# A change to a kernel

A Trainium2 kernel in Tile. Each change is traced through the code before it is run; then its result is given, and at the end why.

## The inputs

From the reference program:

~~~python
D_MODEL = 2048
BATCH = 1
SEQ = 256
DEPTH = 1
A_HEADS = 8
A_HEAD_DIM = 128
A_WIDTH = A_HEADS * A_HEAD_DIM
MOBA_BLOCK = 256
MOBA_TOPK = 3
MOBA_QBLOCK = 64
R_HEADS = 4
R_QK_DIM = 256
R_V_DIM = 512
R_QK_WIDTH = R_HEADS * R_QK_DIM
R_V_WIDTH = R_HEADS * R_V_DIM
R_CHUNK = 256
_FF_RAW = -(-8 * D_MODEL // 3)
D_FF = -(-_FF_RAW // 256) * 256
EPS = 1e-6
SEQ_ALIGN = 256
GLA_HEADS = 4
GLA_DK = 128
GLA_DV = 256
GLA_RANK = 16
GLA_TAU = 16.0
GLA_CHUNK = 64
DIFF_HEADS = 4
DIFF_DQK = 128
DIFF_DV = 2 * DIFF_DQK
Q_BLOCK = 128
D_FF_2 = 5632
CONV_W = 3
GLA_QK = GLA_HEADS * GLA_DK
GLA_V = GLA_HEADS * GLA_DV
DIFF_QK = DIFF_HEADS * 2 * DIFF_DQK
DIFF_V = DIFF_HEADS * DIFF_DV
MIX_WIDTH = GLA_V + DIFF_V
IN_SPLITS = (GLA_QK, GLA_QK, GLA_V, GLA_V, GLA_RANK, DIFF_QK, DIFF_QK, DIFF_V)
IN_COLS = sum(IN_SPLITS)
_drawn_inputs = setup_inputs
def setup_inputs(seed=0):
    out = dict(first_inputs(seed))
    for name, value in second_inputs(seed + 1).items():
        if name != "x":
            out[name + "_2"] = value
    return out
def setup_inputs(seed=0):
    import zlib
    import numpy as np
    out = dict(_drawn_inputs(seed))
    spreads = {}
    factors = {'q_norm': 8.0, 'k_norm': 8.0, 'b_alpha_2': 3.052, 'lambda_q1_2': 8.0, 'conv_b_2': 5.383}
    for name, (base, spread) in spreads.items():
        noise = np.random.default_rng([zlib.crc32(name.encode()), seed]).standard_normal(out[name].shape)
        drawn = base * np.exp(spread * noise) if base else spread * noise
        out[name] = __import__('jax').numpy.asarray(drawn.astype(out[name].dtype))
    for name, factor in factors.items():
        out[name] = (out[name] * factor).astype(out[name].dtype)
    return out
~~~

## The kernel

This version passes the check below. Parts that the changes do not touch are left out, as marked.

~~~python
import math
from collections import deque
from contextlib import ExitStack
import numpy as np
import concourse.bass as bass
import concourse.tile as tile
from concourse import bacc, mybir
from concourse.bass_utils import run_bass_kernel_spmd
F32 = mybir.dt.float32
F32R = mybir.dt.float32r
BF16 = mybir.dt.bfloat16
AF = mybir.ActivationFunctionType
ALU = mybir.AluOpType
AX = mybir.AxisListType
P = 128
S = 256
D = 2048
KT = D // P
EPS = 1e-6
FF = 5632
NG = FF // 512
PARTS = ((0, 6), (6, NG))
A_HEADS = 8
R_HEADS = 4
G_HEADS = 4
D_HEADS = 4
LEVELS = (1, 2, 4, 8, 16, 32, 64)
NEG = -1.0e30
SC128 = 128 ** -0.5
SLOTS = 15
LEAD_DMA = 6
LEAD_SPLIT = 4
RAW_BUFS = 4
PART_BUFS = 5
ACC_BUFS = 4
M_BUFS = 4
class Sched:
    def __init__(self, nc, wpool, parts, room, roomy):
        self.nc, self.wp = nc, wpool
        self.blocks, self.plan = [], []
        for b in parts:
            if not isinstance(b, tuple):
                self.blocks.append(b)
                self.plan.append(("all", len(self.blocks) - 1))
            else:
                self.blocks += b[1:]
                n = len(self.blocks)
                self.plan.append((b[0], n - 2 if b[0] == "left" else n - 1))
        self.room, self.roomy = room, roomy
        self.n_dma = self.n_split = self.pos = 0
        self.raw, self.parts = {}, {}
        self.now = 0
        self.mixed = None
        self.hold = None
        self.timed = deque()
        self.work = (deque(), deque())
        self.pre, self.post = [], []
        self.ended = deque()
    def later(self, n, fn):
        self.timed.append((self.now + n, fn))
    @staticmethod
    def cuts(block, n):
        return [slice(0, n)] if block else [slice(0, n // 2), slice(n // 2, n)]
    def load(self, upto):
        upto = self.plan[min(upto, len(self.plan) - 1)][1]
        while self.n_dma <= upto:
            src = self.blocks[self.n_dma]
            n = src.shape[1]
            raw = self.wp.tile([P, 1024], F32, name="wraw", tag="wraw", bufs=RAW_BUFS)
            for c in self.cuts(self.n_dma, n):
                self.nc.sync.dma_start(raw[:, c], src[:, c])
                if self.n_dma == 0:
                    self.between()
            self.raw[self.n_dma] = raw
            self.n_dma += 1
    def split(self, upto):
        nc = self.nc
        if self.hold is not None:
            upto = min(upto, self.hold)
        while self.n_split <= min(upto, len(self.plan) - 1):
            self.load(self.n_split)
            raw = self.source(self.n_split)
            n = raw.shape[-1]
            if self.n_split in self.roomy:
                both = self.room([P, 2, 1024], F32R, name="wparts")
                hi, lo = both[:, 0], both[:, 1]
            else:
                hi = self.wp.tile([P, 1024], F32R, name="whi", tag="whi", bufs=PART_BUFS)
                lo = self.wp.tile([P, 1024], F32R, name="wlo", tag="wlo", bufs=PART_BUFS)
            for c in self.cuts(self.n_split, n):
                nc.scalar.activation(hi[:, c], raw[:, c], AF.Copy)
                self.sums(self.n_split + 1)
                nc.vector.tensor_tensor(lo[:, c], raw[:, c], hi[:, c].bitcast(F32), op=ALU.subtract)
                if self.n_split == 0:
                    self.between()
            self.parts[self.n_split] = (hi, lo)
            self.n_split += 1
    def source(self, i):
        kind, b = self.plan[i]
        if kind == "all":
            return self.raw.pop(b)
        if kind == "left":
            return self.raw[b]
        if kind == "right":
            self.raw.pop(b - 1)
            return self.raw.pop(b)[:, 512:]
        return self.mixed[:, ("sums1", "sums2").index(kind)]
# ... lines 108 to 114 left out
        tt = self.nc.vector.tensor_tensor
# ... lines 116 to 123 left out
    def advance(self, g):
        where = next(g, None)
        if where == "pre":
            self.pre.append(g)
        elif where == "post":
            self.post.append(g)
    def take(self, n=1):
        pre, self.pre = self.pre, []
        for g in pre:
            self.advance(g)
        last = self.pos + n - 1
        self.load(last + LEAD_DMA if self.hold is None else min(last + LEAD_DMA, self.hold + RAW_BUFS))
        self.split(self.pos + (1 if n > 1 else LEAD_SPLIT - (self.pos < 16)))
        post, self.post = self.post, []
        for g in post:
            self.advance(g)
        got = [self.parts.pop(self.pos + i) for i in range(n)]
        self.pos += n
        return got
    def more(self):
        self.hold += 1
        self.split(self.hold)
        self.load(self.n_split - 1 + RAW_BUFS)
    def end(self, banks, cond, fn, *args):
        self.ended.append((banks, cond, fn, args))
    def drain(self, most=0):
        while self.ended:
            banks, cond, fn, args = self.ended[0]
            if not cond():
                if sum(e[0] for e in self.ended) <= most:
                    return
                if not self.step():
                    assert self.timed
                    self.run_timed()
                continue
            self.ended.popleft()
            g = fn(*args)
            if g is not None:
                self.advance(g)
    def run_timed(self):
        self.now += 1
        due = [f for n, f in self.timed if n <= self.now]
        self.timed = deque((n, f) for n, f in self.timed if n > self.now)
        for f in due:
            f()
    def tick(self):
        self.run_timed()
        self.step()
    def step(self):
        some = False
        for w in self.work:
            while w:
                try:
                    next(w[0])
                    some = True
                    break
                except StopIteration:
                    w.popleft()
        return some
    def flush(self):
        self.drain()
        while self.timed or self.pre or self.post:
            for g in [*self.pre, *self.post]:
                (self.pre if g in self.pre else self.post).remove(g)
                self.advance(g)
            self.run_timed()
def body(ctx, tc, A, out):
    nc = tc.nc
    cst = ctx.enter_context(tc.tile_pool(name="cst", bufs=1))
    big = ctx.enter_context(tc.tile_pool(name="big", bufs=SLOTS))
    wpool = ctx.enter_context(tc.tile_pool(name="wpool", bufs=1))
    tmp = ctx.enter_context(tc.tile_pool(name="tmp", bufs=1))
    ps = ctx.enter_context(tc.tile_pool(name="ps", bufs=1, space=bass.MemoryType.PSUM))
    ctx.enter_context(tc.manual_schedule())
    def slot(shape, dt=F32, name="slot"):
        return big.tile(shape, dt, name=name, tag="T8", bufs=SLOTS)
    def t256(name):
        return tmp.tile([P, S], F32, name=name, tag="u", bufs=6)
    def t384(name):
        return tmp.tile([P, 384], F32, name=name, tag="v", bufs=5)
    def t512(name):
        return tmp.tile([P, 512], F32, name=name, tag="w", bufs=6)
    def small(n, name, bufs=2):
        return tmp.tile([P, n], F32, name=name, tag=name, bufs=bufs)
    def mtile():
        return ps.tile([P, 512], F32, name="m", tag="m", bufs=M_BUFS)
    def acc_tile():
        return ps.tile([P, 512], F32, name="acc", tag="acc", bufs=ACC_BUFS)
    late = []
    def const(name, queue=None):
        src = A[name]
        t = cst.tile(list(src.shape), F32, name="c_" + name, tag="c_" + name)
        if queue is None:
            late.append((t, src))
        else:
            queue.dma_start(t, src)
        return t
    def copy(out, in_, scale=None):
        if scale is None:
            nc.scalar.activation(out, in_, AF.Copy)
        else:
            nc.scalar.activation(out, in_, AF.Identity, scale=scale)
    def tt(out, a, b, op):
        nc.vector.tensor_tensor(out, a, b, op=op)
    def ts(out, a, s, op):
        nc.vector.tensor_scalar(out, a, s, None, op0=op)
    def stt(out, a, s, b, op0, op1):
        nc.vector.scalar_tensor_tensor(out, a, s, b, op0=op0, op1=op1)
    def split(hi, lo, src, scale=None):
        copy(hi, src, scale)
        if scale is None:
            tt(lo, src, hi.bitcast(F32), ALU.subtract)
        else:
            stt(lo, src, scale, hi.bitcast(F32), ALU.mult, ALU.subtract)
    def halves(dst, src, scale=None):
        split(dst[:, 0], dst[:, 1], src, scale)
    def highs_lows(parts):
        highs(parts)
        lows(parts)
    def highs(parts):
        for dst, src, scale in parts:
            copy(dst[:, 0], src, scale)
    def lows(parts):
        for dst, src, scale in parts:
            stt(dst[:, 1], src, scale, dst[:, 0].bitcast(F32), ALU.mult, ALU.subtract)
    def total(out, acc):
        t = tmp.tile([P, S], F32, name="t", tag="t", bufs=2)
        copy(t, acc[:, S:])
        tt(out, acc[:, :S], t, ALU.add)
    def pairs(ap, n=2):
        return ap.rearrange("p (a b) -> p a b", a=n)
    xin = [slot([P, 8, S], name="xin") for _ in range(2)]
# ... lines 256 to 260 left out
    ones = cst.tile([P, P], F32, name="ones")
    nc.vector.memset(ones, 1.0)
    warm = cst.tile([P, 1], F32, name="warm")
    nc.scalar.activation(warm, ones[:, 0:1], AF.Square)
    neghalf = cst.tile([P, 32], F32, name="neghalf")
    nc.vector.memset(neghalf, -0.5)
    junk = cst.tile([P, 512], BF16, name="junk")
    tasks = []
    roomy = set()
    def yes():
        return True
    def chunks(nk, per):
        return [list(range(k, min(k + per, nk))) for k in range(0, nk, per)]
    def T(arr, f, rhs, evac, when=yes):
        Ts([(arr, f)], rhs, [evac], when)
    def Ts(of, rhs, evacs, when=yes):
        ks = chunks(KT, 8)
        blks = [arr[f, :, c[0] * P:(c[-1] + 1) * P] for c in ks for arr, f in of]
        tasks.append(("T", blks, (ks, rhs, evacs, when)))
    def V(arr, g, lhs, evac, cs=range(KT // 2), when=yes):
        blks = [arr[g, c].rearrange("p a b -> p (a b)") for c in cs]
        tasks.append(("V", blks, ([(2 * c, 2 * c + 1) for c in cs], lhs, evac, when)))
    def by_tile(arr, g, lhs, evac_tile, hooks, cs=range(KT // 2)):
        blks = [arr[g, c].rearrange("p a b -> p (a b)") for c in cs]
        n = sum(len(t[1]) for t in tasks)
        roomy.update(range(n + 4, n + len(blks)))
        tasks.append(("B", blks, ([(2 * c, 2 * c + 1) for c in cs], lhs, evac_tile, hooks)))
    def W(arr, order, lhs, evac, evac_tile, hooks):
        order = list(order)
        blks = [arr[h, n] for h in range(2) for n in range(len(order) // 4)]
        n = sum(len(t[1]) for t in tasks)
        roomy.update(range(n + len(order) // 4, n + len(blks)))
        tasks.append(("W", blks, (order, lhs, evac, evac_tile, hooks)))
    def pair_blocks(arr, a, b, order):
        blks = []
        for c, seven in order:
            left, right = [arr[g, c].rearrange("p a b -> p (a b)") for g in (a, b)]
            blks += [("left", left, right), ("sums1",), ("sums2",), ("right",)] if seven else [left, right]
        return blks
    def pairs_of_groups(arr, of, order, lhs, comb, gate, done, first):
        blks = [b for x, y in of for b in pair_blocks(arr, x, y, order)]
        tasks.append(("S", blks, (len(of), order, lhs, comb, gate, done, first)))
    def C(fn):
        tasks.append(("C", [], fn))
    st = {}
    class Norm:
        def __init__(self, name, n, dim=D):
            self.name, self.n, self.dim = name, n, dim
            self.ready = False
            self.part = cst.tile([P, 2, n], F32, name="p_" + name)
            self.r = cst.tile([P, 2], F32, name="r_" + name)
        def feed(self, src, k, i, out=None):
            n = src.shape[-1]
            nc.scalar.activation(junk[:, :n] if out is None else out, src, AF.Square,
                                 accum_out=self.part[:, k, i:i + 1])
        def close(self, k=None):
            ms = small(2, "ms")
            if k is None:
                nc.vector.tensor_reduce(ms, self.part, axis=AX.X, op=ALU.add)
                root(self.r, ms, self.dim)
            else:
                nc.vector.tensor_reduce(ms[:, :1], self.part[:, k], axis=AX.X, op=ALU.add)
                root(self.r[:, k:k + 1], ms[:, :1], self.dim)
        def spread(self):
            m = bcast(self.r)
            self.bc = tmp.tile([P, S], F32, name="rbc", tag="rbc", bufs=1)
            copy(self.bc, m[:, :S])
            self.ready = True
    def root(out, ms, dim):
        nc.vector.tensor_scalar(ms, ms, 1.0 / dim, EPS, op0=ALU.mult, op1=ALU.add)
        nc.gpsimd.tensor_tensor(out, ms, neghalf[:, :ms.shape[-1]], op=ALU.pow)
    nx, n1, n2, nm, n3, nf = [Norm(n, c) for n, c in (("x", 1), ("x1", 4), ("x2", 4), ("m", 4), ("x3", 4), ("f", 5))]
    def bcast(col2):
        m = mtile()
        for k in range(2):
            nc.tensor.transpose(m[:, k * P:(k + 1) * P], col2[:, k:k + 1].to_broadcast([P, P]), ident)
        return m
    def new_h(key, n=4):
        st[key] = [None] * n
        st[("due", key)] = deque()
    def h_tile(key, f):
        if st[key][f // 4] is None:
            st[key][f // 4] = slot([P, 4, 2, S], F32R, name=key)
        return st[key][f // 4][:, f % 4]
    def make(key, f):
        due = st[("due", key)]
        while due and due[0][0] <= f:
            due.popleft()[1]()
    def step_of(key, f, fn, wait):
        entry = (f, fn)
        due = st[("due", key)]
        due.append(entry)
        def run():
            while any(e is entry for e in due):
                due.popleft()[1]()
        q.later(wait, run)
    def rhs_of(key, ahead=3):
        def rhs(k):
            make(key, k + ahead)
            return st[key][k // 4][:, k % 4]
        return rhs
    def turn(m, srcs, j, n=2):
        for i in range(n):
            for k, src in enumerate(srcs):
                nc.tensor.transpose(m[:, (i * len(srcs) + k) * P:][:, :P], src[:, (n * j + i) * P:][:, :P], ident)
    def turned(key, f0, srcs, use=None, then=None, gain=None, wait=2, comb=()):
        def part(j):
            def fn():
                m = mtile()
                turn(m, srcs, j)
                f = f0 + 2 * j
                if use is not None:
                    use(f, m)
                    return
                h_tile(key, f)
                dst = st[key][f // 4][:, f % 4:f % 4 + 2]
                if gain is None:
                    split(dst[:, :, 0], dst[:, :, 1], pairs(m))
                else:
                    highs_lows([(dst[:, i], m[:, cols(i, S)], gain(f + i)) for i in range(2)])
                if f // 2 in comb:
                    combine(key, comb.index(f // 2), m, [gain(f + i) for i in range(2)])
            return fn
        for j in range(2):
            step_of(key, f0 + 2 * j, part(j), wait + j)
            if then is not None:
                step_of(key, f0 + 2 * j, lambda f=f0 + 2 * j: then(f), wait + j + 1)
    def cols(g, n=512):
        return slice(g * n, (g + 1) * n)
    def combine(key, i, m, gain):
        y, s = t512("y"), t512("s4")
        for n in range(2):
            copy(y[:, cols(n, S)], m[:, cols(n, S)], gain[n])
        a11, a21, a12, a22 = [y[:, cols(n, P)] for n in range(4)]
        s1, s2, s3, s4 = [s[:, cols(n, P)] for n in range(4)]
        tt(s1, a21, a22, ALU.add)
        tt(s2, s1, a11, ALU.subtract)
        tt(s3, a11, a21, ALU.subtract)
        tt(s4, a12, s2, ALU.subtract)
        if i % 2 == 0:
            st.setdefault(("comb", key), []).append(slot([P, 2, 2, 512], F32R, name="comb"))
        halves(st[("comb", key)][i // 2][:, i % 2], s)
    def comb_of(key):
        return lambda i, n: st[("comb", key)][i // 2][:, i % 2, :, cols(n, P)]
    hx1 = rhs_of("hx1")
    def alloc(key, shape, n=None, dt=F32):
        def fn():
            st[key] = slot(shape, dt, name=key) if n is None else [slot(shape, dt, name=key) for _ in range(n)]
        C(fn)
    st["qks"] = None
    def qk_evac(key, f, base):
        def evac(acc):
            y = st[key][:, f]
            total(y, acc)
            yield "post"
            sq = tmp.tile([P, S], F32, name="sq", tag="sq", bufs=2)
            nc.scalar.activation(sq, y, AF.Square)
            def stats():
                if st["qks"] is None:
                    st["qks"] = mtile()
                for k in range(2):
                    c = base + 2 * f + k
                    nc.tensor.matmul(st["qks"][:, c:c + 1], sq[:, k * P:(k + 1) * P], ones[:, 0:1],
                                     start=True, stop=True)
            q.later(1, stats)
        return evac
    def raw_evac(key, f):
        return lambda acc: total(st[key][:, f], acc)
    def v_evac(key, g, norm):
        def evac(accs):
            for k in range(2):
                copy(st[key][:, k, cols(g)], accs[k], norm.r[:, k:k + 1])
            yield "pre"
            yield "pre"
            st[(key, g)] = True
        return evac
# ... lines 437 to 499 left out
    def transpose_rows(p):
        m = mtile()
        nc.tensor.transpose(m[:, :P], p[:, :P], ident)
        nc.tensor.transpose(m[:, P:S], p[:, P:S], ident)
        nc.tensor.transpose(m[:, S:384], p[:, S:384], ident)
        pt = t384("pt")
        copy(pt, m[:, :384])
        return pt
# ... lines 508 to 515 left out
        def evac(accs):
            if g % 2 == 0:
                st[f"vr{g // 2}"] = slot([P, 2, 2, 512], name="vr")
            dst = st[f"vr{g // 2}"][:, g % 2]
            for k in range(2):
                sm = small(1, "vsum", 4)
                nc.scalar.activation(dst[:, k], accs[k], AF.Identity, scale=nx.r[:, k:k + 1], accum_out=sm)
                mean = small(1, "vmean", 4)
                ts(mean, sm, 1.0 / 512, ALU.mult)
                ts(dst[:, k], dst[:, k], mean, ALU.subtract)
            yield "pre"
            yield "pre"
            st[("vr", g)] = True
        return evac
    zr = cst.tile([P, R_HEADS, 2], F32, name="zr")
# ... lines 531 to 572 left out
    def gr_evac(g):
        def evac(accs):
            sg = []
            for k in range(2):
                sg.append(t512("sg"))
                nc.scalar.activation(sg[k], accs[k], AF.Silu, scale=nx.r[:, k:k + 1])
            yield "pre"
            for k in range(2):
                stt(sg[k], st["z"][k][:, cols(g)], zr[:, g, k:k + 1], sg[k], ALU.mult, ALU.mult)
            turned("orr", 4 * g, sg, wait=1)
        return evac
    C(lambda: new_h("orr"))
    for g in range(4):
        V(A["w_gr"], g, hx1, gr_evac(g), when=lambda g=g: ("z", g) in st)
    def gate_evac(key, func, n):
        def evac(accs):
            st[key] = [t512("gate") for _ in range(2)]
            for k in range(2):
                nc.scalar.activation(st[key][k], accs[k], func, scale=n.r[:, k:k + 1])
        return evac
    def attn_out(accs):
        for k in range(2):
            tt(st["sa"][k], accs[k], st["sa"][k], ALU.mult)
    def ret_out(g):
        def evac(accs):
            sa, sr = st.pop("sa"), st.pop("sr")
            for k in range(2):
                tt(sr[k], accs[k], sr[k], ALU.mult)
                tt(sr[k], sr[k], sa[k], ALU.add)
            turned("mg", 4 * g, sr)
        return evac
# ... lines 604 to 609 left out
    def load_x1():
        st["x1"] = [slot([P, D], name="x1") for _ in range(2)]
        for k in range(2):
            nc.gpsimd.dma_start(st["x1"][k], A["x_rows"][k])
        new_h("hx2")
    def row_add(key, g, norm, gain, comb=()):
        def evac(accs):
            xs = [st["x1"][k][:, cols(g)] for k in range(2)]
            for k in range(2):
                tt(xs[k], accs[k], xs[k], ALU.add)
            if norm is None:
                return
            yield "pre"
            for k in range(2):
                norm.feed(xs[k], k, g)
            turned(key, 4 * g, xs, gain=lambda f: gains[gain][:, f:f + 1], wait=1, comb=comb)
            if g == 3:
                q.later(1, norm.close)
        return evac
    SEVEN = (0, 1, 2)
    ORDER = [(3, False), (0, True), (4, False), (1, True), (5, False), (2, True), (6, False), (7, False)]
    C(load_x1)
    for g in range(4):
        V(A["w_out"], g, rhs_of("mg"), row_add("hx2", g, n1, "norm_ffn", SEVEN))
    for a, b in PARTS:
        C(lambda n=b - a: new_h("act", n))
        pairs_of_groups(A["w_f1"], [(j, NG + j) for j in range(a, b)], ORDER, rhs_of("hx2"), comb_of("hx2"), n1, "act",
                        (b - a) % 2)
        if a:
            C(lambda: new_h("hx3"))
        for g in range(4):
            V(A["w_f1o"], g, lambda k, a=a: rhs_of("act")(k - 4 * a),
              row_add("hx3", g, n2 if a else None, "attn_pre_norm_2"), cs=range(2 * a, 2 * b))
    C(lambda: q.later(4, n2.spread))
    hx3 = rhs_of("hx3")
    def scaled_evac(key, f, n):
        def evac(acc):
            y = st[key][:, f]
            total(y, acc)
            tt(y, y, n.bc, ALU.mult)
        return evac
    def ga_evac(acc):
        g = t256("gaT")
        total(g, acc)
        tt(g, g, n2.bc, ALU.mult)
        nc.vector.memset(g[32:33, :], 1.0)
        st["gaT"] = g
        q.work[0].append(gla_scores())
    mk = cst.tile([P, 8, P], BF16, name="mk")
    def gla_scores():
# ... lines 660 to 678 left out
        nc.scalar.activation(e, e, AF.Exp, scale=-1.0)
# ... lines 680 to 693 left out
        for h in range(G_HEADS):
            qT, kT = st["gqk"][:, h], st["gqk"][:, 4 + h]
            hs = slice(h * P, (h + 1) * P)
            E = slot([P, 8, S], name="E")
# ... lines 698 to 747 left out
    def gqk_done():
        st["gqk_done"] = True
# ... lines 750 to 799 left out
    def rows_of(pt, v, h):
        m = mtile()
        c = slice(h * S, (h + 1) * S)
        nc.tensor.matmul(m[:, :S], pt[:, :P], v[:, 0, c], start=True, stop=True)
        nc.tensor.matmul(m[:, S:], pt[:, P:S], v[:, 0, c], start=True, stop=False)
        nc.tensor.matmul(m[:, S:], pt[:, S:], v[:, 1, c], start=False, stop=True)
        return m
    def row_stats(m, out, scale=1.0):
        ss = small(2, "ss")
        for k in range(2):
            nc.scalar.activation(junk[:, :S], m[:, cols(k, S)], AF.Square, accum_out=ss[:, k:k + 1])
        yield
        root(out, ss, 256 / scale)
# ... lines 813 to 829 left out
    def dqk_evac(h, i):
        def evac(acc):
            if h % 2 == 0 and i == 0:
                st.setdefault("dqk", []).append(slot([P, 8, S], name="dqk"))
            y = st["dqk"][h // 2][:, 4 * (h % 2) + i]
            total(y, acc)
            if i >= 2:
                tt(y, y, n2.bc, ALU.mult)
            if i == 3:
                yield "post"
                st[("dqk", h)] = True
        return evac
# ... lines 842 to 849 left out
    def gg_evac(g):
        def evac(accs):
            th = [t512("th") for _ in range(2)]
            for k in range(2):
                nc.scalar.activation(th[k], accs[k], AF.Tanh, scale=st["hr"][:, k:k + 1])
            yield "pre"
            for k in range(2):
                stt(th[k], th[k], 1.0, accs[k], ALU.add, ALU.mult)
                for i in range(2):
                    h = 2 * g + i
                    stt(th[k][:, cols(i, S)], th[k][:, cols(i, S)], zr[:, h, k:k + 1], st["og"][:, k, cols(h, S)],
                        ALU.mult, ALU.mult)
            turned("og_hl", 4 * g, th, gain=lambda f: gains["gla_norm_2"][:, f % 2:f % 2 + 1], wait=1)
        return evac
    C(lambda: new_h("og_hl", 2))
    for g in range(2):
        V(A["w_gg"], g, hx3, gg_evac(g), when=lambda g=g: ("og", 2 * g + 1) in st)
    def all_mixed():
        q.drain()
        while "ob_done" not in st:
            assert q.step() or "ob_done" in st
        st["mm"] = [slot([P, D], name="mm") for _ in range(2)]
        st["post"] = slot([P, D], name="post")
        nc.gpsimd.dma_start(st["post"], A["attn_post_norm_2"])
        new_h("hx4")
    C(all_mixed)
    og_hl = rhs_of("og_hl")
    def mixed(k):
        return og_hl(k) if k < 8 else st["ob"][k // 4 - 2][:, k % 4]
    def mix_part(acc, k, i, c):
        nm.feed(acc, k, i)
        tt(st["mm"][k][:, c], acc, st["post"][:, c], ALU.mult)
    def wo2_evac(g):
        def evac(accs):
            for k in range(2):
                mix_part(accs[k], k, g, cols(g))
        return evac
    MIX = [4, 5, 6, 7, 0, 1, 2, 3]
    for g in range(3):
        V(A["w_o_2"], g, mixed, wo2_evac(g), cs=MIX)
    def wo2_tile(k, acc):
        mix_part(acc, k, 3, cols(3))
        nm.close(k)
    def x4_row(k, g):
        x, y = [st[n][k][:, cols(g)] for n in ("x1", "mm")]
        stt(x, y, nm.r[:, k:k + 1], x, ALU.mult, ALU.add)
    def x4_feed(k, g):
        n3.feed(st["x1"][k][:, cols(g)], k, g)
    def x4_turn(k, g):
        m = mtile()
        turn(m, [st["x1"][k][:, cols(g)]], 0, 4)
        parts = [(h_tile("hx4", f)[:, :, cols(k, P)], m[:, cols(f - 4 * g, P)], gains["ffn_pre_norm_2"][:, f:f + 1])
                 for f in range(4 * g, 4 * g + 4)]
        highs(parts)
        st[("low", k, g)] = parts
    def x4_low(k, g):
        lows(st.pop(("low", k, g)))
# ... lines 907 to 911 left out
    x4_hooks = {
        (0, 0): [(x4_turn, 0, 3)], (0, 1): [(x4_low, 0, 3)], (0, 2): [(x4_row, 1, 0)],
        (0, 3): [(x4_turn, 1, 0), (x4_row, 1, 1)], (0, 4): [(x4_low, 1, 0), (x4_turn, 1, 1)],
        (0, 5): [(x4_row, 1, 2), (x4_low, 1, 1)], (0, 6): [(x4_turn, 1, 2), (x4_row, 1, 3)],
        (0, 7): [(x4_low, 1, 2), (x4_turn, 1, 3)], (1, 0): [(x4_low, 1, 3), more],
        (1, 1): [more, (x4_feed, 0, 0), (x4_feed, 0, 1)], (1, 2): [more, (x4_feed, 0, 2), (x4_feed, 0, 3)],
        (1, 3): [more, (x4_feed, 1, 0), (x4_feed, 1, 1)], (1, 4): [more, (x4_feed, 1, 2), (x4_feed, 1, 3)],
        (1, 6): [n3.close]}
    cw, cb = gains["conv_w_2"], gains["conv_b_2"]
    def scaled(name, accs, n):
        y = [t512(name) for _ in range(2)]
        for k in range(2):
            copy(y[k], accs[k], n.r[:, k:k + 1])
        return y
    def conv(f0):
        def use(f, m):
            c = t512("cv")
            st[("cv", f)] = c
            f += f0
            for i in range(2):
                nc.scalar.activation(c[:, cols(i, S)], m[:, cols(i, S)], AF.Identity,
                                     scale=cw[:, 2, f + i:f + i + 1], bias=cb[:, f + i:f + i + 1])
            for i in range(2):
                y, x = c[:, cols(i, S)], m[:, cols(i, S)]
                stt(y[:, 1:], x[:, :S - 1], cw[:, 1, f + i:f + i + 1], y[:, 1:], ALU.mult, ALU.add)
                stt(y[:, 2:], x[:, :S - 2], cw[:, 0, f + i:f + i + 1], y[:, 2:], ALU.mult, ALU.add)
        return use
    def gelu(f):
        c = st[("cv", f)]
        nc.scalar.activation(c, c, AF.Gelu_apprx_tanh)
    def gated(f, m):
        make("conv", f)
        c = st[("cv", f)]
        tt(c, m, c, ALU.mult)
    def act_split(f):
        h_tile("act", f)
        dst = st["act"][f // 4][:, f % 4:f % 4 + 2]
        split(dst[:, :, 0], dst[:, :, 1], pairs(st.pop(("cv", f))))
    def f2_evac(key, j, use, then):
        def evac(accs):
            turned(key, 4 * j, scaled("ab", accs, n3), use, then)
        return evac
    st["first"] = []
    def first_tile(k, acc):
        st["first"].append(acc)
        if k:
            q.end(2, yes, f2_evac("conv", 0, conv(0), gelu), st["first"])
    def f_out(g, part):
        def evac(accs):
            for k in range(2):
                y = st["ff"][k][:, cols(g)]
                if part == 0:
                    copy(y, accs[k])
                else:
                    out_sum(accs[k], k, g, cols(g))
            if part:
                yield "pre"
                for k in range(2):
                    out_gain(k, cols(g))
        return evac
    def out_sum(acc, k, i, c):
        y = st["ff"][k][:, c]
        tt(y, acc, y, ALU.add)
        nf.feed(y, k, i)
    def out_gain(k, c):
        y = st["ff"][k][:, c]
        tt(y, y, st["post"][:, c], ALU.mult)
    def f_last(accs):
        for k in range(2):
            out_sum(accs[k][:, :S], k, 3, cols(6, S))
        for k in range(2):
            out_gain(k, cols(6, S))
    def out_row(k, g):
        x, y = [st[n][k][:, cols(g)] for n in ("x1", "ff")]
        stt(y, y, nf.r[:, k:k + 1], x, ALU.mult, ALU.add)
        nc.sync.dma_start(out[k][:, cols(g)], y)
    def f_tile(k, acc):
        out_sum(acc[:, :S], k, 4, cols(7, S))
        nf.close(k)
        out_gain(k, cols(7, S))
        if k:
            for g in range(4):
                out_row(k, g)
    hx4 = lambda k: st["hx4"][k // 4][:, k % 4]
    def act_row(k):
        return st["act"][k // 4][:, k % 4]
    def start_ff():
        st["ff"] = [slot([P, D], name="ff") for _ in range(2)]
        st["post"] = slot([P, D], name="post")
        nc.gpsimd.dma_start(st["post"], A["ffn_post_norm_2"])
    for a, b in PARTS:
        C(lambda n=b - a: (new_h("act", n), new_h("conv", 0)))
        for j in range(a, b):
            if j:
                V(A["w_f2"], j, hx4, f2_evac("conv", j - a, conv(4 * a), gelu))
            else:
                by_tile(A["w_f2"], 0, hx4, first_tile, x4_hooks)
            V(A["w_f2"], NG + j, hx4, f2_evac("act", j - a, gated, act_split))
        if a == 0:
            C(start_ff)
        for g in range(4 if a == 0 else 3):
            V(A["w_f2o"], g, lambda k, a=a: rhs_of("act", 5)(k - 4 * a), f_out(g, a), cs=range(2 * a, 2 * b))
    W(A["w_f2os"], range(4 * PARTS[1][0], 4 * NG), lambda k: act_row(k - 4 * PARTS[1][0]), f_last, f_tile,
      {(1, g): [(out_row, 0, g)] for g in range(4)})
    blocks = [b for t in tasks for b in t[1]]
    q = Sched(nc, wpool, blocks, slot, roomy)
    new_h("hx1")
    loads = iter(range(0, 16, 2))
    hxs = iter(range(16))
    def load_xin(n=1):
        for f in [next(loads) for _ in range(n)]:
            nc.sync.dma_start(xin[f // 8][:, f % 8:f % 8 + 2], A["x"][:, f:f + 2])
    def split_x(n):
        for f in [next(hxs) for _ in range(n)]:
            halves(h_tile("hx1", f), xin[f // 8][:, f % 8], g_mix[:, f:f + 1])
    q.between = lambda: load_xin(2)
    q.load(0)
    load_xin()
# ... lines 1030 to 1053 left out
    q.work[0].append(x_stats())
    def row_products(accs, parts, ks, lhs, toks, n, first, last):
        hi, lo = parts
        for k in toks:
            for i, kk in enumerate(ks):
                x = lhs(kk)[:, :, k * P:(k + 1) * P]
                w = slice(i * n, (i + 1) * n)
                b, e = first and i == 0, last and i == len(ks) - 1
                nc.tensor.matmul(accs[k], x[:, 0], hi[:, w], start=b, stop=False)
                nc.tensor.matmul(accs[k], x[:, 0], lo[:, w], start=False, stop=False)
                nc.tensor.matmul(accs[k], x[:, 1], hi[:, w], start=False, stop=e)
    def by_tiles(ks, accs, lhs, n, evac_tile, hooks):
        kept = []
        q.hold = q.pos + len(ks)
        for t in range(2):
            for i, kk in enumerate(ks):
# ... lines 1070 to 1072 left out
                for fn in hooks.get((t, i), ()):
                    if isinstance(fn, tuple):
                        fn[0](*fn[1:])
                    else:
                        fn()
                if t == 0:
                    q.tick()
            evac_tile(t, accs[t])
        q.hold = None
    def three(acc, x, w, at, start, stop):
        hi, lo = [p[:, cols(at)] for p in w]
        nc.tensor.matmul(acc, x[:, 0], hi, start=start, stop=False)
        nc.tensor.matmul(acc, x[:, 0], lo, start=False, stop=False)
        nc.tensor.matmul(acc, x[:, 1], hi, start=False, stop=stop)
    def turn_act(key, f0, rows, tile):
        for j in range(2):
            m = tile()
            turn(m, rows, j)
            f = f0 + 2 * j
            h_tile(key, f)
            dst = st[key][f // 4][:, f % 4:f % 4 + 2]
            split(dst[:, :, 0], dst[:, :, 1], pairs(m))
    def pair_products(count, order, lhs, comb, norm, key, first):
        sevens = [i for i, (c, seven) in enumerate(order) if seven]
        prev = None
        for n in range(count):
            own, shared = (acc_tile, mtile) if (n + first) % 2 == 0 else (mtile, acc_tile)
            for i, (c, seven) in enumerate(order):
                b, e = i == 0, i == len(order) - 1
                a = [lhs(2 * c + k)[:, :, cols(t, P)] for t in range(2) for k in range(2)]
                a11, a12, a21, a22 = a
                w, = q.take()
                if seven:
                    b, e = i == sevens[0], i == sevens[-1]
                    s1, s2, s3, s4 = [comb(sevens.index(i), k) for k in range(4)]
                    if b:
                        p1, p5, p7, p6 = [shared() for _ in range(4)]
                    three(p1, a11, w, 0, b, e)
                    three(c11, a12, w, 1, False, False)
# ... lines 1112 to 1122 left out
                    if e:
                        g = [t512("g"), t512("g")]
                        u = [t512("u5"), t512("u5")]
                        copy(g[0], p1)
                        tt(u[0], p6, g[0], ALU.add)
                        tt(g[1], p7, u[0], ALU.add)
                        tt(u[0], p5, u[0], ALU.add)
                        tt(u[1], p5, g[1], ALU.add)
                else:
                    if b:
                        c11, c21 = own(), own()
                    for k in range(2):
                        three(c11, a[k], w, k, b and k == 0, e and k == 1)
                    for k in range(2):
                        three(c21, a[2 + k], w, k, b and k == 0, e and k == 1)
                    if e:
                        if prev is not None:
                            turn_act(key, 4 * (n - 1), prev, shared)
                        for k, acc in enumerate((c11, c21)):
                            tt(g[k], acc, g[k], ALU.add)
                        for k in range(2):
                            nc.scalar.activation(g[k], g[k], AF.Silu, scale=norm.r[:, k:k + 1])
                    q.tick()
                    w, = q.take()
                    if b:
                        c12, c22 = own(), own()
                    for k in range(2):
                        three(c12, a[k], w, k, b and k == 0, e and k == 1)
                    for k in range(2):
                        three(c22, a[2 + k], w, k, b and k == 0, e and k == 1)
                    if e:
                        for k, acc in enumerate((c12, c22)):
                            tt(u[k], acc, u[k], ALU.add)
                        for k in range(2):
                            stt(g[k], u[k], norm.r[:, k:k + 1], g[k], ALU.mult, ALU.mult)
                        prev = g
                q.drain(ACC_BUFS)
                q.tick()
        turned(key, 4 * (count - 1), prev)
    for kind, blks, what in tasks:
        if kind == "C":
            what()
        elif kind == "S":
            q.drain(ACC_BUFS - 2)
            pair_products(*what)
        elif kind == "T":
            ks, src, evac, when = what
            q.drain(ACC_BUFS - len(evac))
            accs = [acc_tile() for _ in evac]
            first, last = ks[0][0], ks[-1][-1]
            for chunk in ks:
                src(chunk[0])
# ... lines 1175 to 1236 left out
        start, end = blk * L, blk * L + L - 1
# ... lines 1238 to 1247 left out
def _tblk(w):
    k, f = w.shape
    return np.ascontiguousarray(w.reshape(k // P, P, f // P, P).transpose(2, 1, 0, 3).reshape(f // P, P, k))
def _vblk(w):
    k, f = w.shape
    return np.ascontiguousarray(w.reshape(k // (2 * P), 2, P, f // 512, 512).transpose(3, 0, 2, 1, 4))
def _wblk(w, order):
    k = w.shape[0] // P
    w = w[:, -512:].reshape(k, P, 2, 256)[list(order)]
    return np.ascontiguousarray(w.reshape(len(order) // 4, 4, P, 2, 256).transpose(3, 0, 2, 1, 4).reshape(2, -1, P, 1024))
def _cols(g):
    return np.ascontiguousarray(g.reshape(-1, P).T)
def _layout(a):
# ... lines 1261 to 1282 left out
    up[:16] = a["w_alpha_up_2"][0]
    up[32] = a["b_alpha_2"][0]
    r["w_alpha_up_2"] = up
    r["w_o_2"] = _vblk(a["w_o_2"][0])
    r["w_f2"] = _vblk(a["w_ffn_in_2"][0])
    r["w_f2o"] = _vblk(a["w_ffn_out_2"][0])
    r["w_f2os"] = _wblk(a["w_ffn_out_2"][0], range(4 * PARTS[1][0], 4 * NG))
    for n in ("attn_post_norm_2", "ffn_post_norm_2"):
        r[n] = np.ascontiguousarray(np.broadcast_to(a[n][0], (P, D)))
    for n in ("norm_mix", "norm_ffn", "attn_pre_norm_2", "ffn_pre_norm_2", "gla_norm_2", "diff_norm_2", "conv_b_2"):
        r[n] = _cols(a[n][0])
    r["conv_w_2"] = np.ascontiguousarray(a["conv_w_2"][0].reshape(3, FF // P, P).transpose(2, 0, 1))
    r["qk_norm"] = np.stack([a["q_norm"][0], a["k_norm"][0]], axis=1)
    r["lams"] = np.stack([a[n][0] for n in ("lambda_q1_2", "lambda_q2_2", "lambda_k1_2", "lambda_k2_2")], axis=1)
    return r
def kernel(**inputs):
    arrays = _layout({n: np.asarray(v) for n, v in inputs.items()})
    nc = bacc.Bacc("TRN2", target_bir_lowering=False, num_devices=1, dynamic_dma_scratch_size=4096)
    aps = {n: nc.dram_tensor("in_" + n, v.shape, F32, kind="ExternalInput").ap() for n, v in arrays.items()}
    out = nc.dram_tensor("out", (2, P, D), F32, kind="ExternalOutput").ap()
    with tile.TileContext(nc) as tc, ExitStack() as ctx:
        body(ctx, tc, aps, out)
    r = run_bass_kernel_spmd(nc, [{"in_" + n: v for n, v in arrays.items()}], core_ids=[0])
    got = r.results[0]["out"]
    return np.ascontiguousarray(got.reshape(1, S, D))
~~~

## The check

Each version is built for the chip and then run in the instruction-level simulator with its race detector on. The run must end, and the outputs must be finite and agree with the reference within bounds. A version can fail by a data race, a semaphore race, a deadlock, NaN or inf, wrong values, a read of memory that it has not written, or a refusal by the build. The simulator fills memory that was never written with NaN and refuses most reads of bytes that still belong to an earlier tile. Tile gives a tile its slot at its first write; tiles of one tag take their slots in the order in which the code first writes them, while other ready work may be reordered; a deadlock over slots is found when the kernel is built.

## Change 1, to the kernel above

~~~diff
--- before.py
+++ after.py
@@ -20,6 +20,7 @@
 FF = 5632
 NG = FF // 512
 PARTS = ((0, 6), (6, NG))
+PARTS_2 = ((0, 4), (4, 8), (8, NG))
 A_HEADS = 8
 R_HEADS = 4
 G_HEADS = 4
@@ -297,9 +298,9 @@
             left, right = [arr[g, c].rearrange("p a b -> p (a b)") for g in (a, b)]
             blks += [("left", left, right), ("sums1",), ("sums2",), ("right",)] if seven else [left, right]
         return blks
-    def pairs_of_groups(arr, of, order, lhs, comb, gate, done, first):
+    def pairs_of_groups(arr, of, order, lhs, comb, after, first):
         blks = [b for x, y in of for b in pair_blocks(arr, x, y, order)]
-        tasks.append(("S", blks, (len(of), order, lhs, comb, gate, done, first)))
+        tasks.append(("S", blks, (len(of), order, lhs, comb, after, first)))
     def C(fn):
         tasks.append(("C", [], fn))
     st = {}
@@ -363,10 +364,11 @@
         for i in range(n):
             for k, src in enumerate(srcs):
                 nc.tensor.transpose(m[:, (i * len(srcs) + k) * P:][:, :P], src[:, (n * j + i) * P:][:, :P], ident)
-    def turned(key, f0, srcs, use=None, then=None, gain=None, wait=2, comb=()):
+    def turned(key, f0, srcs, use=None, then=None, gain=None, wait=2, comb=(),
+               tile=mtile):
         def part(j):
             def fn():
-                m = mtile()
+                m = tile()
                 turn(m, srcs, j)
                 f = f0 + 2 * j
                 if use is not None:
@@ -388,9 +390,12 @@
     def cols(g, n=512):
         return slice(g * n, (g + 1) * n)
     def combine(key, i, m, gain):
-        y, s = t512("y"), t512("s4")
+        y = t512("y")
         for n in range(2):
             copy(y[:, cols(n, S)], m[:, cols(n, S)], gain[n])
+        sums_of(key, i, y)
+    def sums_of(key, i, y):
+        s = t512("s4")
         a11, a21, a12, a22 = [y[:, cols(n, P)] for n in range(4)]
         s1, s2, s3, s4 = [s[:, cols(n, P)] for n in range(4)]
         tt(s1, a21, a22, ALU.add)
@@ -400,6 +405,14 @@
         if i % 2 == 0:
             st.setdefault(("comb", key), []).append(slot([P, 2, 2, 512], F32R, name="comb"))
         halves(st[("comb", key)][i // 2][:, i % 2], s)
+    def combine_later(key, cs):
+        for i, c in enumerate(cs):
+            y = t512("y")
+            x = st[key][c // 2][:, 2 * c % 4:2 * c % 4 + 2].bitcast(F32)
+            tt(pairs(y), x[:, :, 0], x[:, :, 1], ALU.add)
+            yield
+            sums_of(key, i, y)
+            yield
     def comb_of(key):
         return lambda i, n: st[("comb", key)][i // 2][:, i % 2, :, cols(n, P)]
     hx1 = rhs_of("hx1")
@@ -631,10 +644,42 @@
     C(load_x1)
     for g in range(4):
         V(A["w_out"], g, rhs_of("mg"), row_add("hx2", g, n1, "norm_ffn", SEVEN))
+    def turn_act(f0, rows, tile):
+        for j in range(2):
+            m = tile()
+            turn(m, rows, j)
+            f = f0 + 2 * j
+            h_tile("act", f)
+            dst = st["act"][f // 4][:, f % 4:f % 4 + 2]
+            split(dst[:, :, 0], dst[:, :, 1], pairs(m))
+    def free_sums():
+        q.mixed = None
+    class Gated:
+        def __init__(self, count):
+            self.count = count
+        def last(self, n, shared):
+            if n:
+                turn_act(4 * (n - 1), self.rows, shared)
+        def left(self, n, accs, g, own):
+            for k in range(2):
+                tt(g[k], accs[k], g[k], ALU.add)
+            for k in range(2):
+                nc.scalar.activation(g[k], g[k], AF.Silu, scale=n1.r[:, k:k + 1])
+            self.rows = g
+        def right(self, n, accs, u, own):
+            g = self.rows
+            for k in range(2):
+                tt(u[k], accs[k], u[k], ALU.add)
+            for k in range(2):
+                stt(g[k], u[k], n1.r[:, k:k + 1], g[k], ALU.mult, ALU.mult)
+            if n == self.count - 1:
+                turned("act", 4 * n, g, tile=own)
     for a, b in PARTS:
         C(lambda n=b - a: new_h("act", n))
-        pairs_of_groups(A["w_f1"], [(j, NG + j) for j in range(a, b)], ORDER, rhs_of("hx2"), comb_of("hx2"), n1, "act",
-                        (b - a) % 2)
+        pairs_of_groups(A["w_f1"], [(j, NG + j) for j in range(a, b)], ORDER, rhs_of("hx2"), comb_of("hx2"),
+                        Gated(b - a), (b - a) % 2)
+        if a:
+            C(free_sums)
         if a:
             C(lambda: new_h("hx3"))
         for g in range(4):
@@ -947,10 +992,26 @@
         h_tile("act", f)
         dst = st["act"][f // 4][:, f % 4:f % 4 + 2]
         split(dst[:, :, 0], dst[:, :, 1], pairs(st.pop(("cv", f))))
-    def f2_evac(key, j, use, then):
+    def f2_evac(key, j, use, then, tile=mtile):
         def evac(accs):
-            turned(key, 4 * j, scaled("ab", accs, n3), use, then)
+            turned(key, 4 * j, scaled("ab", accs, n3), use, then, tile=tile)
         return evac
+    class Convolved:
+        def __init__(self, f0, j0):
+            self.f0, self.j0 = f0, j0
+        def last(self, n, shared):
+            pass
+        def rows(self, accs, y):
+            for k in range(2):
+                tt(y[k], accs[k], y[k], ALU.add)
+            for k in range(2):
+                copy(y[k], y[k], n3.r[:, k:k + 1])
+        def left(self, n, accs, g, own):
+            self.rows(accs, g)
+            turned("conv", 4 * (self.j0 + n), g, conv(self.f0), gelu, tile=own)
+        def right(self, n, accs, u, own):
+            self.rows(accs, u)
+            turned("act", 4 * (self.j0 + n), u, gated, act_split, tile=own)
     st["first"] = []
     def first_tile(k, acc):
         st["first"].append(acc)
@@ -962,9 +1023,11 @@
                 y = st["ff"][k][:, cols(g)]
                 if part == 0:
                     copy(y, accs[k])
+                elif part < PARTS_2[-1][0]:
+                    tt(y, accs[k], y, ALU.add)
                 else:
                     out_sum(accs[k], k, g, cols(g))
-            if part:
+            if part == PARTS_2[-1][0]:
                 yield "pre"
                 for k in range(2):
                     out_gain(k, cols(g))
@@ -997,22 +1060,25 @@
         return st["act"][k // 4][:, k % 4]
     def start_ff():
         st["ff"] = [slot([P, D], name="ff") for _ in range(2)]
+    def load_post():
         st["post"] = slot([P, D], name="post")
         nc.gpsimd.dma_start(st["post"], A["ffn_post_norm_2"])
-    for a, b in PARTS:
+    ORDER_2 = [(3, False), (4, False), (0, True), (5, False), (1, True), (2, True), (6, False), (7, False)]
+    end = PARTS_2[-1][0]
+    for a, b in PARTS_2:
         C(lambda n=b - a: (new_h("act", n), new_h("conv", 0)))
-        for j in range(a, b):
-            if j:
-                V(A["w_f2"], j, hx4, f2_evac("conv", j - a, conv(4 * a), gelu))
-            else:
-                by_tile(A["w_f2"], 0, hx4, first_tile, x4_hooks)
-            V(A["w_f2"], NG + j, hx4, f2_evac("act", j - a, gated, act_split))
         if a == 0:
-            C(start_ff)
-        for g in range(4 if a == 0 else 3):
+            by_tile(A["w_f2"], 0, hx4, first_tile, x4_hooks)
+            C(lambda: q.work[0].append(combine_later("hx4", SEVEN)))
+            V(A["w_f2"], NG, hx4, f2_evac("act", 0, gated, act_split, acc_tile))
+        js = range(max(a, 1), b)
+        pairs_of_groups(A["w_f2"], [(j, NG + j) for j in js], ORDER_2, hx4, comb_of("hx4"),
+                        Convolved(4 * a, js[0] - a), len(js) % 2)
+        C(start_ff if a == 0 else load_post if a == end else lambda: None)
+        for g in range(4 if a < end else 3):
             V(A["w_f2o"], g, lambda k, a=a: rhs_of("act", 5)(k - 4 * a), f_out(g, a), cs=range(2 * a, 2 * b))
-    W(A["w_f2os"], range(4 * PARTS[1][0], 4 * NG), lambda k: act_row(k - 4 * PARTS[1][0]), f_last, f_tile,
-      {(1, g): [(out_row, 0, g)] for g in range(4)})
+    W(A["w_f2os"], range(4 * end, 4 * NG), lambda k: act_row(k - 4 * end), f_last, f_tile,
+      {(1, 0): [(out_row, 0, 0)], (1, 1): [(out_row, 0, 1), (out_row, 0, 2)], (1, 2): [(out_row, 0, 3)]})
     blocks = [b for t in tasks for b in t[1]]
     q = Sched(nc, wpool, blocks, slot, roomy)
     new_h("hx1")
@@ -1084,17 +1150,8 @@
         nc.tensor.matmul(acc, x[:, 0], hi, start=start, stop=False)
         nc.tensor.matmul(acc, x[:, 0], lo, start=False, stop=False)
         nc.tensor.matmul(acc, x[:, 1], hi, start=False, stop=stop)
-    def turn_act(key, f0, rows, tile):
-        for j in range(2):
-            m = tile()
-            turn(m, rows, j)
-            f = f0 + 2 * j
-            h_tile(key, f)
-            dst = st[key][f // 4][:, f % 4:f % 4 + 2]
-            split(dst[:, :, 0], dst[:, :, 1], pairs(m))
-    def pair_products(count, order, lhs, comb, norm, key, first):
+    def pair_products(count, order, lhs, comb, after, first):
         sevens = [i for i, (c, seven) in enumerate(order) if seven]
-        prev = None
         for n in range(count):
             own, shared = (acc_tile, mtile) if (n + first) % 2 == 0 else (mtile, acc_tile)
             for i, (c, seven) in enumerate(order):
@@ -1136,12 +1193,8 @@
                     for k in range(2):
                         three(c21, a[2 + k], w, k, b and k == 0, e and k == 1)
                     if e:
-                        if prev is not None:
-                            turn_act(key, 4 * (n - 1), prev, shared)
-                        for k, acc in enumerate((c11, c21)):
-                            tt(g[k], acc, g[k], ALU.add)
-                        for k in range(2):
-                            nc.scalar.activation(g[k], g[k], AF.Silu, scale=norm.r[:, k:k + 1])
+                        after.last(n, shared)
+                        after.left(n, (c11, c21), g, own)
                     q.tick()
                     w, = q.take()
                     if b:
@@ -1151,14 +1204,9 @@
                     for k in range(2):
                         three(c22, a[2 + k], w, k, b and k == 0, e and k == 1)
                     if e:
-                        for k, acc in enumerate((c12, c22)):
-                            tt(u[k], acc, u[k], ALU.add)
-                        for k in range(2):
-                            stt(g[k], u[k], norm.r[:, k:k + 1], g[k], ALU.mult, ALU.mult)
-                        prev = g
+                        after.right(n, (c12, c22), u, own)
                 q.drain(ACC_BUFS)
                 q.tick()
-        turned(key, 4 * (count - 1), prev)
     for kind, blks, what in tasks:
         if kind == "C":
             what()
@@ -1286,7 +1334,7 @@
     r["w_o_2"] = _vblk(a["w_o_2"][0])
     r["w_f2"] = _vblk(a["w_ffn_in_2"][0])
     r["w_f2o"] = _vblk(a["w_ffn_out_2"][0])
-    r["w_f2os"] = _wblk(a["w_ffn_out_2"][0], range(4 * PARTS[1][0], 4 * NG))
+    r["w_f2os"] = _wblk(a["w_ffn_out_2"][0], range(4 * PARTS_2[-1][0], 4 * NG))
     for n in ("attn_post_norm_2", "ffn_post_norm_2"):
         r[n] = np.ascontiguousarray(np.broadcast_to(a[n][0], (P, D)))
     for n in ("norm_mix", "norm_ffn", "attn_pre_norm_2", "ffn_pre_norm_2", "gla_norm_2", "diff_norm_2", "conv_b_2"):
~~~

### Trace

1. Hunks in order.
 - `PARTS_2 = ((0, 4), (4, 8), (8, NG))`: group ranges for the second FFN.
 - `pairs_of_groups` / `pair_products`: `after` replaces `gate, done` / `norm, key`.
 - `turned(..., tile=mtile)`: the PSUM tag of the transposes becomes selectable.
 - `combine` is cut into `combine` and `sums_of`; `combine_later` is new (tag "w", two "comb" slots of T8).
 - `turn_act`, `free_sums`, `Gated`: the old epilogue moved, and `q.mixed = None` after the first FFN.
 - `f2_evac(..., tile)` and `Convolved`: the epilogue for `w_f2` pairs.
 - `f_out`: a middle accumulate branch.
 - `start_ff` / `load_post`: `post` loads later.
 - The loop over `PARTS_2` with `ORDER_2`; W over 12 tiles with new hooks; `_layout` repacks `w_f2os`.

2. `Gated` against the removed code. `last` turns the previous rows through `shared` before `left` adds `c11, c21`; `right` scales as before. The final `turned` moves from after the loop into `right`, one tick earlier, with `tile=own`. Is that bank tag right? For 6 pairs, `first` = 0 and n = 5 gives (5+0)%2 = 1, so own is `mtile`. For 5 pairs, `first` = 1 and n = 4 gives 5%2 = 1, again `mtile`. The tag is the same as the old call, and c11..c22 in it are read by `tt` before the parts run.

3. T8 slots, 15 available, counted by live range. Old peak: x1 2, hx4 4, act 6, ff 2, post 1 = 15. New part 0 and part 1: x1 2, hx4 4, comb 2, mixed 1 (seemingly one slot; its allocation in `sums` is left out), act 4, ff 2 = 15. Does `post` make it 16? `load_post` runs only at `a == end`, where act needs 3: 2+4+2+1+3+2+1 = 15. Later W's roomy blocks add 3, but hx4, comb and mixed have had their last reads by then: 2+2+3+1+3 = 11. The count just fits.
 Part 1's act tiles are first written from its second pair on, after all of part 0's `w_f2o` matmuls, so part 0's four slots come back first. `free_sums` stops the first FFN's mixed tile from living on into the second.

4. Slots near `by_tile`: the roomy blocks (4), x1 2 and hx4 4 make 10 while t = 1 runs; mm's last reads are the `x4_row` hooks by (0, 6). comb is first written in ticks after `by_tile`, so 10+2 fits even before the roomy tiles go.

5. `combine_later`: `x = st[key][c // 2][:, 2 * c % 4:2 * c % 4 + 2]`. c=0 gives tile 0 rows 0:2, c=1 gives tile 0 rows 2:4, c=2 gives tile 1 rows 0:2, that is f = 2c and 2c+1. hi + lo restores the gained value into `pairs(y)` [P, 2, 256], the layout that `combine` writes. Is every hx4 byte written first? `x4_low, 1, 3` at hook (1, 0) is the last; the generator is queued by the C task after `by_tile`. Closed.
 Does comb exist when the first seven reads it? There are six generator steps. `ORDER_2` has two plain entries before c=0, and each has two ticks in the printed code, so four steps run there even if the V task gave none (its lines are left out). i=0 needs two steps, and i=1 and i=2 come at positions 4 and 5, after further ticks.

6. `pair_products` with `ORDER_2`. Entry 0 is (3, False), so c11..c22 are started at i = 0 before any seven adds with `start=False`. Sevens sit at i = 2, 4, 5; p1, p5, p7, p6 start at 2 and are evacuated at 5. Entry 7 is plain and closes the c accumulators after g and u exist. Part of the seven branch is left out; it is unchanged.

7. PSUM tags, 4+4 banks. Let L be `now` at `left`. Conv parts run at L+2 and L+3, act parts (from `right` at L+1) at L+3 and L+4, all in `own`. In pair n+1, `own` of pair n becomes `shared`, first taken at i = 2. Do the four transposes come before it? The pair-end tick is L+2; i=0 ticks to L+4 and i=1 to L+6; the seven starts at L+6. All four m tiles and their readers precede p1 in the code. Each m replaces one of c11, c21, c12, c22, all read by then. `own` is bound when `left` is called, so the swap does not disturb it.
 Part 0: 3 pairs, `first` = 1, own runs m, acc, m. `w_f2` block NG before it turns through `acc_tile`, while n = 0 takes c11 from `mtile`; its four acc tiles are two accumulators and two turns, done before `shared` (acc) at i = 2. Part 1 (4 pairs, first 0) and part 2 (3, first 1) both end in `mtile`, leaving acc to the `w_f2o` groups.

8. Tag "w", 6 buffers. In a pair: g 2, u 2, cv 2 = 6; the last cv read is `act_split` at L+5, and the next g is written at i = 5. Around block NG: cv 2 and ab 2, plus y and s = 6, with y dead after `sums_of`. At most six are live in code order, so no slot cycle appears.

9. Adjacent sevens at positions 4 and 5: can the second pair's weight sums overwrite `mixed` too early? The body of `sums` is left out. Its call, `self.sums(self.n_split + 1)`, looks one plan entry ahead, and four entries (left, sums1, sums2, right) lie between one left and the next, so the splits of the earlier sums come first. Raw tiles, 4 buffers: with A at p..p+3 and B at p+4..p+7, loading B's right happens at plan p+5, when splits stand at p+2, so A 2 + B 2 = 4. At p+9: B 2 and two plain blocks, 4. It fits.

10. `Convolved` values. `rows` adds the c and product sums, then scales by `n3.r`, as `scaled` did; `n3.close` is hook (1, 6), earlier. Keys: part 0 has js 1..3, j0 = 1, f from 4; part 1 has j0 = 0 and `conv(16)`, so cw columns start at 16. `gated` calls `make("conv", f)`, which runs conv and gelu for that f before the read. VectorE reads one PSUM input per instruction, which the Trainium skill (PSUM page) sets as the limit.

11. `f_out`: part 0 copies, 4 adds, 8 goes to `out_sum` and, after "pre", `out_gain`. Group 3 receives parts 0 and 4 in `range(4)` and part 8 by W, as `f_last` and `f_tile` expect. nf columns 0..4 each get fed.

12. W: order `range(32, 44)`, 12 tiles, 3 blocks per half; `_wblk` reshapes to (2, 3, P, 1024), matching `arr[h, n]` for n < 3. Roomy covers n+3..n+5. Hooks (1,0), (1,1), (1,2) emit rows 0, 1+2, 3 exactly once, after `nf.close(0)` at the end of t = 0. A hook at (1, 3) would never fire, and none is left there. Row k = 1 comes from `f_tile`. The parts of W and `by_tiles` that are left out take `order` and hooks as arguments.

13. Names: `end` is a local of `body` read by late lambdas; the printed part of `body` binds it once, though lines there are left out. The `end` in the host code is in another function.

14. No fault is found. The riskiest new access is the reuse of `own` banks for the conv and act transposes just before they become `shared`; the two plain entries opening `ORDER_2` close it. The slot total sits at exactly 15, the second risk, along with the unseen `sums` under adjacent sevens. The forecast is that the version passes.

Verdict before the run: it passes the check (chance of passing: 84 in 100).

### Result

The version passed the check. It also gave the right result on a Trainium2 chip.

## Why change 1 passed

A near version produced NaN or inf:

~~~text
output 0 (1, 256, 2048): relative error nan (under 2e-2 is asked for); farthest at (0, 0, 1536): nan for 0.6803966164588928; 65536 of 524288 elements are not finite
~~~

From that version to this one:

~~~diff
--- before.py
+++ after.py
@@ -1079,5 +1079,5 @@
             V(A["w_f2o"], g, lambda k, a=a: rhs_of("act", 5)(k - 4 * a), f_out(g, a), cs=range(2 * a, 2 * b))
     W(A["w_f2os"], range(4 * end, 4 * NG), lambda k: act_row(k - 4 * end), f_last, f_tile,
-      {(1, g): [(out_row, 0, g)] for g in range(4)})
+      {(1, 0): [(out_row, 0, 0)], (1, 1): [(out_row, 0, 1), (out_row, 0, 2)], (1, 2): [(out_row, 0, 3)]})
     blocks = [b for t in tasks for b in t[1]]
     q = Sched(nc, wpool, blocks, slot, roomy)
~~~

The place where the near version broke was the final output hooks. `PARTS_2` ends in `(8, NG)`, so W covers `range(32, 44)`: 12 tiles, and `_wblk` gives 12 // 4 = 3 blocks per half. `by_tiles` looks up `hooks.get((t, i), ())` with `i` from `enumerate(ks)`, so with one entry per block t = 1 reaches only (1, 0), (1, 1) and (1, 2). The older last part held 20 tiles, 5 blocks, so `range(4)` fitted there.

In the near version, `{(1, g): [(out_row, 0, g)] for g in range(4)}` still holds a key (1, 3) that no iteration asks for. `out_row(0, 3)` is never emitted, and its DMA to `out[0][:, cols(3)]` never exists. The message matches exactly: the element that it names is (0, 0, 1536), the start of columns 1536 to 2047, and 128 rows × 512 columns = 65536 elements keep the NaN of memory that was never written.

The passing hooks put rows 0, 1+2 and 3 on three keys. `f_tile` calls `nf.close(0)` at the end of t = 0, before any of them, and writes the k = 1 rows itself. The deciding rule comes from the code, and the NaN fill from the stated check. The chip gave the right result for the passing version; the near one on a chip is not run.

The trace in hindsight. The forecast was right. Step 12 decided it: three blocks per half, and "A hook at (1, 3) would never fire, and none is left there." The pass settles the doubts in steps 3, 9 and 14 about the 15 slots and adjacent sevens for this build. Steps 3 and 9 rested on the left-out `sums`, step 6 on the left-out seven branch, step 5 on the left-out V lines only beyond its printed ticks, and step 12 on the left-out W lines. Step 14 ranked bank reuse as riskiest, above the hooks.

To carry over. When a change alters how many blocks a task has, recount every dictionary of hooks keyed by block index: a key past the last index is silently never called, and the output that it would have stored stays unwritten.
